# A change to a kernel

A Trainium2 kernel in Tile. Each change is traced through the code before it is run; then its result is given, and at the end why.

## The inputs

From the reference program:

~~~python
D_MODEL = 1024
BATCH = 1
SEQ = 512
DEPTH = 1
HEAD_DIM = 64
RWKV_WIDTH = D_MODEL // 2
RWKV_HEADS = RWKV_WIDTH // HEAD_DIM
DECAY_LORA = 64
ICLR_LORA = 64
RWKV_GN_EPS = 64e-5
NSA_WIDTH = D_MODEL // 4
NSA_HEADS = NSA_WIDTH // HEAD_DIM
N_BRANCH = 3
CMP_BLOCK = 32
CMP_STRIDE = 16
SEL_BLOCK = 64
SEL_TOPK = 16
WINDOW = 512
MEM_LEN = 256
MEM_WIDTH = D_MODEL // 4
MEM_HEADS = 4
MEM_HEAD_DIM = MEM_WIDTH // MEM_HEADS
MIX_WIDTH = RWKV_WIDTH + NSA_WIDTH + MEM_WIDTH
ROPE_THETA = 500000.0
ROPE_DIM = HEAD_DIM // 4
Q_BLOCK = 128
NORM_EPS = 1e-6
NEG_INF = -1e30
FORCE_SCORE = 1e4
RWKV_SIZES = (RWKV_WIDTH, RWKV_WIDTH, RWKV_WIDTH, RWKV_WIDTH, DECAY_LORA, ICLR_LORA)
NSA_SIZES = (NSA_WIDTH, NSA_WIDTH, NSA_HEADS * N_BRANCH) + (HEAD_DIM,) * 6
MEM_SIZES = (MEM_WIDTH, MEM_WIDTH)
RWKV_COLS = sum(RWKV_SIZES)
NSA_COLS = sum(NSA_SIZES)
MEM_COLS = sum(MEM_SIZES)
IN_COLS = RWKV_COLS + NSA_COLS + MEM_COLS
DEPTH_2 = 2
CHUNK = 64
QBLOCK = 128
EPS = 1e-6
SB_DH = 64
def setup_inputs(seed=0):
    out = dict(first_inputs(seed))
    for name, value in second_inputs(seed + 1).items():
        if name != "x":
            out[name + "_2"] = value
    return out
def setup_inputs(seed=0):
    import zlib
    import numpy as np
    out = dict(_drawn_inputs(seed))
    spreads = {}
    factors = {'rwkv_w_up': 8.0,
     'rwkv_k_k': 3.803,
     'rwkv_ln_w': 3.191,
     'rwkv_ln_b': 6.769,
     'nsa_gate_b': 4.463,
     'nsa_out_g': 2.962,
     'mem_out_g': 2.835,
     'ev_norm_2': 3.02,
     'diff_lq1_2': 8.0,
     'diff_subln_2': 5.265,
     'mla_g_cq_2': 8.0,
     'mla_g_ckv_2': 8.0,
     'od_norm_2': 6.231,
     'xa_norm_2': 8.0,
     'xa_mem_norm_2': 8.0,
     'final_norm_2': 2.845}
    for name, (base, spread) in spreads.items():
        noise = np.random.default_rng([zlib.crc32(name.encode()), seed]).standard_normal(out[name].shape)
        drawn = base * np.exp(spread * noise) if base else spread * noise
        out[name] = jnp.asarray(drawn.astype(out[name].dtype))
    for name, factor in factors.items():
        out[name] = (out[name] * factor).astype(out[name].dtype)
    return out
~~~

## The kernel

This version passes the check below. Parts that the changes do not touch are left out, as marked.

~~~python
import math
from collections import namedtuple
from contextlib import ExitStack, contextmanager
import numpy as np
import concourse.bass as bass
import concourse.tile as tile
from concourse import mybir
F32 = mybir.dt.float32
F32R = mybir.dt.float32r
BF16 = mybir.dt.bfloat16
AF = mybir.ActivationFunctionType
ALU = mybir.AluOpType
AX = mybir.AxisListType
P = 128
T = 512
# ... lines 16 to 19 left out
NCH = T // CH
MASKED = -float(2.0 ** 100)
EPS = 1e-6
# ... lines 23 to 28 stand in the diff
        "nsa_cmp_k_w2", "nsa_cmp_v_w1", "nsa_cmp_v_w2", "nsa_gate_b", "nsa_out_g", "mem_norm_g",
        "w_mem_kv", "mem_out_g", "w_out", "norm_final_g", "mem_2", "ev_norm_2", "ev_w_in_2",
        "diff_lq1_2", "diff_lk1_2", "diff_lq2_2", "diff_lk2_2", "diff_subln_2", "mla_g_cq_2",
        "mla_w_uq_2", "mla_g_ckv_2", "mla_w_ukv_2", "ev_w_out_2", "od_norm_2", "sb_w_in_2",
        "sb_w_out_2", "xa_norm_2", "xa_mem_norm_2", "xa_wq_2", "xa_wkv_2", "xa_wo_2", "mlp_norm_2",
        "mlp_w1_2", "mlp_w2_2", "final_norm_2"]
_VECS = [("rwkv_mu", 17), ("rwkv_w0", 4), ("rwkv_a0", 4), ("rwkv_k_k", 4), ("rwkv_k_a", 4),
         ("rwkv_r_k", 4), ("rwkv_ln_w", 4), ("rwkv_ln_b", 4), ("nsa_out_g", 2), ("mem_out_g", 2),
         ("norm_in_g", 8), ("mem_norm_g", 8), ("norm_final_g", 8), ("ev_norm_2", 8), ("od_norm_2", 8),
         ("diff_subln_2", 1), ("mla_g_cq_2", 2), ("mla_g_ckv_2", 1),
         ("xa_norm_2", 16), ("xa_mem_norm_2", 16), ("mlp_norm_2", 16), ("final_norm_2", 8)]
def _tables():
# ... lines 41 to 49 left out
    out["seg"] = np.broadcast_to((np.arange(T) % CH != 0), (P, T)).astype(np.float32)
# ... lines 51 to 53 left out
    u = np.arange(T)[None, :] - 3 * P
    out["dist"] = np.where((np.arange(T)[None, :] - 3 * P) // CH <= p // CH, -np.abs(p - u) * 8.0,
                           MASKED).astype(np.float32)
    blk = 16 * np.arange(32)[None, None, :] + 31
    tt = (np.arange(NT)[None, :, None] * P + np.arange(P)[:, None, None])
    ok = (blk <= tt) & (np.arange(32)[None, None, :] < 31)
    out["cmpmask"] = ok.reshape(P, NT * 32).astype(np.float32)
    def rope(theta, h):
        inv = (np.float32(theta) ** (-np.arange(h, dtype=np.float32) / np.float32(h))).astype(np.float32)
        ang = (np.arange(T, dtype=np.float32)[:, None] * inv[None, :]).astype(np.float32).astype(np.float64)
# ... lines 64 to 66 left out
    out["ropem"] = rope(10000.0, 32)
    return out
def tile_kernel(ctx, tc, a, cst, cols, out, dbg=None):
# ... lines 70 to 76 stand in the diff
    const = ctx.enter_context(tc.tile_pool(name="const", bufs=1))
# ... lines 78 to 87 stand in the diff
        return banks.tile([P, 512], F32, name="psc", tag="psc")
    def ps_f():
        return banks.tile([P, 512], F32, name="psf", tag="psf")
# ... lines 91 to 94 left out
    def ps_x():
        return of(ps_r, ps_c, ps_f)
    def ps_any():
        return of(ps_r, ps_c, ps_f, acc_ps)
    def paged(pool, tag, n):
        return lambda name, dt=F32: pool.tile([P, T], dt, name=name, tag=tag, bufs=n)
    px = paged(pages, "px", 8)
    def pair(name, dt=F32):
        t_ = pages.tile([P, 2, T], dt, name=name, tag="py", bufs=10)
        return t_[:, 0], t_[:, 1]
    role = {}
    def page(kind):
        def new(name, dt=F32):
# ... lines 108 to 115 stand in the diff
        return pair(name, F32R)
    @contextmanager
    def space(name, side, *kinds, wides=0, mem=0):
        with tc.tile_pool(name=name, bufs=1, side=side, reuse_waits="tile") as pool:
            for *ks, n in kinds:
                for k in ks:
                    role[k] = paged(pool, ks[0], n)
            if wides:
                role["wide"] = lambda name: pool.tile([P, 1024], F32, name=name, tag="wide", bufs=wides)
            if mem:
                role["mem"] = lambda name: pool.tile([P, 256], F32, name=name, bufs=1)
            yield
# ... lines 128 to 134 stand in the diff
    K = {}
    def load_const(n, new=pf):
        off, w = cols[n]
        K[n] = new("k_" + n)[:, :w] if w > P else small.tile([P, w], F32, name="k_" + n, bufs=1)
# ... lines 139 to 141 left out
    vec = const.tile([P, nvec], F32, name="vec")
    nc.scalar.dma_start(out=vec, in_=a["vecs"])
    off, w = cols["ident"]
    ident = const.tile([P, P], F32, name="ident")
# ... lines 146 to 152 left out
    ones = const.tile([P, 1], F32, name="ones")
    V.memset(ones, 1.0)
    lam = const.tile([P, 1], F32, name="lam")
# ... lines 156 to 166 stand in the diff
            V.tensor_tensor(out=lo, in0=src, in1=hi.bitcast(F32), op=ALU.subtract)
        else:
            S.activation(hi, src, AF.Copy, scale=scale)
            V.scalar_tensor_tensor(out=lo, in0=src, scalar=scale, in1=hi.bitcast(F32), op0=ALU.mult,
                                   op1=ALU.subtract)
    def wsplit(shape, loads):
        raw = wpool.tile(shape, F32, name="wraw", tag="wraw", bufs=2)
        for sel, src in loads:
            nc.sync.dma_start(out=sel(raw), in_=src)
        hi = wpool.tile(shape, F32R, name="whi", tag="whi", bufs=2)
        lo = wpool.tile(shape, F32R, name="wlo", tag="wlo", bufs=2)
        split(raw, hi, lo)
        return hi, lo
    def wunit(W, k0, nk, c0, w):
        rows = lambda k, n, c, w_: W[k * P:(k + n) * P, c:c + w_].rearrange("(k p) c -> p k c", p=P)
        if isinstance(c0, tuple):
            wh = w // len(c0)
            return wsplit([P, nk, w], [(lambda r, i=i: r[:, :, i * wh:(i + 1) * wh], rows(k0, nk, c, wh))
                                       for i, c in enumerate(c0)])
        return wsplit([P, nk, w], [(lambda r: r, rows(k0, nk, c0, w))])
    def proj_T(W, c0, w, X, evac, N=T, k0=0, bank=acc_ps, pre=()):
        nk = len(X)
# ... lines 189 to 193 left out
        for c, cw in parts:
            nm = cw // P
            accs = [bank() for _ in range(nm)]
            for u in range(0, nk, 4):
                hi, lo = pre[u // 4] if pre else wunit(W, k0 + u, 4, c, cw)
                for m in range(nm):
                    for k in range(4):
                        xh, xl = X[u + k]
# ... lines 202 to 210 left out
    def proj_N(W, c0, w, X, evac, ntok=NT, k0=0, bank=acc_ps):
        nk = len(X)
        for c in range(0, w, 256):
            cw = min(256, w - c)
            units = [wunit(W, k0 + u, 4, c0 + c, cw) for u in range(0, nk, 4)]
            for t in range(ntok):
                acc = bank()
                ts_ = slice(t * P, (t + 1) * P)
                for kk in range(nk):
                    hi, lo = units[kk // 4]
                    xh, xl = X[kk]
# ... lines 222 to 226 left out
    def proj_wide(W, c0, w, X, evac):
        nk = len(X)
        accs = [bank() for bank in (acc_ps, ps_f) for _ in range(2)]
        for u in range(0, nk, 2):
            hi, lo = wunit(W, u, 2, c0, w)
            for t in range(NT):
                ts_ = slice(t * P, (t + 1) * P)
                for k in range(2):
                    xh, xl = X[u + k]
# ... lines 236 to 242 left out
        V.tensor_scalar(dst, src, scale, eps, op0=ALU.mult, op1=ALU.add)
        return G.tensor_tensor(out=dst, in0=dst, in1=mhalf[:, :dst.shape[1]], op=ALU.pow)
    xT = []
    class Norm:
        def __init__(self, gname=None, g0=0, engines=(G,)):
# ... lines 248 to 251 left out
        def square(self, ss, j, x_, engines=None, scale=1.0):
# ... lines 253 to 257 left out
            else:
                sq = psq("sq")
# ... lines 260 to 277 left out
        def broadcast(self, rn):
# ... lines 279 to 281 left out
            rb = prb("rb")
# ... lines 283 to 312 left out
    class Last(Norm):
        def part(self, j):
            V.tensor_scalar(xT[j], xT[j], vcol("final_norm_2", j), None, op0=ALU.mult)
        def finish(self):
            _, rb = super().finish()
# ... lines 318 to 320 left out
    def out_proj(W, X, nm):
        def evac(j, ps):
            V.tensor_tensor(out=xT[j], in0=xT[j], in1=ps, op=ALU.add)
            nm.add(j)
        yield from proj_T(W, 0, D, X, evac, bank=ps_any)
    def softmax_map(ps, E, sm, scale=1.0):
        nm = small.tile([P, 1], F32, name="nm", tag="nm")
        V.tensor_reduce(nm, ps, axis=AX.X, op=ALU.max, negate=True)
        if not isinstance(scale, float) or scale != 1.0:
            V.tensor_scalar(nm, nm, scale, None, op0=ALU.mult)
        S.activation(E, ps, AF.Exp, bias=nm, scale=scale, accum_out=sm)
    def column(name):
        return small.tile([P, 1], F32, name=name, tag=name, bufs=6)
    def times_v(ps, E, n, v, w, eng=None):
# ... lines 335 to 341 left out
    def heads_rs(sq_of, n, dv, eps, new=psq):
        ss = small.tile([P, n], F32, name="nh_ss", tag="nh_ss" + new.__name__)
        sq = new("nh_sq")
# ... lines 345 to 353 left out
    def to_feature(srcs, dst, scale=None, bank=ps_x):
# ... lines 355 to 358 left out
    def stack_q(src, dst, scale=None):
# ... lines 360 to 367 left out
    def stack_v(src, dst, n, scale):
        d4 = dst[:, :n * P].rearrange("p (h s d) -> p h s d", s=2, d=64)
        s3 = src.rearrange("p (h d) -> p h d", d=64)
        S.activation(d4[:, :, 0], s3, AF.Copy, scale=scale)
        V.scalar_tensor_tensor(out=d4[:, :, 1], in0=s3, scalar=scale, in1=d4[:, :, 0].bitcast(F32), op0=ALU.mult,
                               op1=ALU.subtract)
    def whole_v(dst, po, hs, os_):
        S.copy(dst[hs], po[os_])
        V.tensor_tensor(out=dst[hs], in0=po[hs], in1=dst[hs], op=ALU.add)
    def stacked_qk(ps, q, k, lo, t, n, start=True, stop=False):
# ... lines 378 to 380 left out
    held = []
    def hold(job):
        held.append(job)
# ... lines 384 to 386 left out
    def load_x(each=lambda j: None):
        for j in range(KD):
            t_ = px("xT")
# ... lines 390 to 404 stand in the diff
                hm.append((hp[0][:, cs], hp[1][:, cs]))
            if known:
                pass
            elif q == 0:
                S.activation(ss, t_, AF.Square)
            else:
                S.activation(t_, t_, AF.Square)
                G.tensor_tensor(out=ss, in0=ss, in1=t_, op=ALU.add)
            yield
        if known:
            return
        pt = bank()
        for t in range(2):
            for i in range(2):
                PE.matmul(pt[:, t:t + 1], ss[:, 256 * i + t * P:256 * i + (t + 1) * P], ones, start=(i == 0),
                          stop=(i == 1))
        rn = res["rn"] = small.tile([P, 2], F32, name="mrn_" + name, bufs=1)
        rsqrt(rn, pt[:, :2], 1.0 / D, EPS)
# ... lines 423 to 429 stand in the diff
        V.tensor_copy(identb, ident)
        for n in ("causal", "strict", "chunk"):
# ... lines 432 to 436 left out
        for i in (1, 2):
            lql = pe("lam")
            lq, lk = lql[:, :64], lql[:, 64:128]
            for t_, n in ((lq, f"diff_lq{i}_2"), (lk, f"diff_lk{i}_2")):
                src = a[n]
                nc.sync.dma_start(out=t_, in_=bass.AP(tensor=src.tensor, offset=src.offset, ap=[[0, P], [1, 64]]))
# ... lines 443 to 446 left out
            e.append(e_)
        V.tensor_tensor(out=lam, in0=e[0], in1=e[1], op=ALU.subtract)
        V.tensor_scalar(lam, lam, lam_init, None, op0=ALU.add)
    def first_block():
        Y = [None] * KD
        mp, np_, late = {}, {}, []
        with space("first", "left", ("pf", "e", "o", NF - 1), ("vs", 4)), space("yb", "right", ("yb", 4)):
            with space("proj", "right", ("h", 16), ("rb", 1)):
                with space("pu", "left", ("u", 2), wides=1):
                    with space("feat", "left", ("ft", "ss", "sq", 6), ("ft1", 6), ("c", 3)):
                        W, nrm, pre = a["w_in"][0], [], []
                        nm = Norm("norm_in_g", 0, (G, V))
                        def start(j):
                            nm.part(j)
                            if j % 4 == 0:
                                pre.append(wunit(W, j, 4, 2048, 128))
                        load_x(start)
                        h = nm.h
                        def norms():
                            for j in range(KD):
                                nm.square(nm.ss, j, xT[j])
                            nrm.extend(nm.finish())
                        lora = pcs("lora")
                        run(shifted(h, nrm, W, 2048, 128, [lora], [16], norms, pre, ps_f))
                        xT.clear()
# ... lines 472 to 481 stand in the diff
                run(R.chunks())
                run(nsa_proj(h, nrm, W, np_))
                run(memory_q(h, nrm, W, mp))
            with space("att", "right", ("nk", 4), ("e", 4), ("et", 4), ("mo", 6)):
                ng = nsa(np_, late)
# ... lines 487 to 492 stand in the diff
        second_pages()
        nm = Twice("norm_final_g", "ev_norm_2")
        run(out_proj(a["w_out"][0], Y, nm))
        return nm
    def by_row(dst, rb):
        def evac(m, ps):
            V.tensor_tensor(out=dst[m], in0=ps, in1=rb[:, :ps.shape[1]], op=ALU.mult)
        return evac
    def by_token(dst, rn, eng="a"):
        def evac(t, c, w, ps):
            if eng == "a":
                S.activation(dst(t, c, w), ps, AF.Copy, scale=rn[:, t:t + 1])
            else:
                V.tensor_scalar(dst(t, c, w), ps, rn[:, t:t + 1], None, op0=ALU.mult)
        return evac
    def shifted(h, nrm, W, c0, w, dst, mus, before=None, pre=(), bank=acc_ps):
        def evac(m, ps):
            if before:
                before()
            raw = px("raw")
            V.tensor_tensor(out=raw, in0=ps, in1=nrm[1], op=ALU.mult)
            df = px("df")
            G.tensor_tensor(out=df[:, 1:], in0=raw[:, :T - 1], in1=raw[:, 1:], op=ALU.subtract)
            S.mul(df[:, 0:1], raw[:, 0:1], -1.0)
            V.scalar_tensor_tensor(out=dst[m], in0=df, scalar=vcol("rwkv_mu", mus[m]), in1=raw, op0=ALU.mult,
                                   op1=ALU.add)
        yield from proj_T(W, c0, w, h, evac, bank=bank, pre=pre)
    Rwkv = namedtuple("Rwkv", "pairs inverse gates chunks")
    def rwkv(h, nrm, W, lora, Y):
# ... lines 522 to 550 left out
        KB, AR, vs, bo, pc, gt = [], [], [], [], [], []
        def pairs():
# ... lines 553 to 558 left out
            def features(j):
                rT, kT, vT = rkv[j]
                bank, new = ((ps_r, pft), (ps_c, pft1))[j % 2]
# ... lines 562 to 586 left out
                sq = new("ksq")
# ... lines 588 to 598 left out
                kb, ar = (pages.tile([P, NCH, 2, CH], F32, name=n, tag="py", bufs=10) for n in ("kb", "ar"))
# ... lines 600 to 619 left out
                V.tensor_tensor(out=r_, in0=c3(rT), in1=c3(Pb), op=ALU.mult)
                pbn = bank()
# ... lines 622 to 625 left out
                for l_, x_ in ((KB, kb), (AR, ar), (vs, vT), (bo, bon), (pc, pcj)):
                    l_.append(x_)
            run(project(0))
            for j in range(4):
                if j < 3:
                    run(project(j + 1))
                yield from features(j)
        def gates():
            gt.extend(px("gT") for _ in range(4))
# ... lines 635 to 640 stand in the diff
        wk = {}
        def inverse():
            Ld = wide("Ld").rearrange("p (i j) -> p i j", j=32)
# ... lines 644 to 663 left out
            for j in range(4):
                bs = slice(8 * j, 8 * j + 8)
                yb = pyb("Yb").rearrange("p (b x i) -> p b x i", x=2, i=32)
# ... lines 667 to 670 left out
                Lx = page("lx")("Lx")[:, :256].rearrange("p (b t) -> p b t", t=32)
# ... lines 672 to 676 left out
                for hh in range(2):
# ... lines 678 to 680 left out
                    S.activation(yb[q0, :, 1], pl[q0, 1], AF.Copy, scale=-1.0)
                Yb.append(yb.rearrange("p b x i -> p b (x i)"))
        order = [(j + i, g) for j in (0, 2) for g in range(2) for i in range(2)]
        def prep(it):
            j, g = order[it]
            bank = ps_r
# ... lines 687 to 693 stand in the diff
            mask = lambda lo, p_: prm[p_, None, lo:lo + CH].to_broadcast([p_.stop, NB, CH])
            for h_, hs in enumerate(H):
                pk = b4(bank())
# ... lines 697 to 701 left out
            pt = b4(bank())
            for bi, c in enumerate(cs):
                PE.transpose(pt[0:64, bi], c3(vs[j])[:, c], ident)
            S.copy(VS[0:64], pt[0:64])
            yield
            pt = bank()
# ... lines 708 to 737 left out
        def scan(it):
            j, g = order[it]
            MM, Kn, VS, WT, Gn = wk.pop(it)
            bank = ps_c()
# ... lines 742 to 768 left out
            S.copy(ys[j][:, 256 * g:256 * g + 256], bank[:, 256:])
        def close(j):
# ... lines 771 to 774 left out
            yc = pcl("yc")
            V.tensor_tensor(out=c3(yc), in0=y3, in1=mean[:, :, None].to_broadcast([P, NCH, CH]), op=ALU.subtract)
            rs = heads_rs(c3(yc), NCH, CH, 64e-5, pcl)
            V.tensor_tensor(out=c3(yc), in0=c3(yc), in1=rs[:, :, None].to_broadcast([P, NCH, CH]), op=ALU.mult)
            yT = pcl("yT")
            for g_ in range(2):
# ... lines 781 to 783 left out
                for hs in H:
                    V.tensor_scalar(c3(yT)[hs, 4 * g_:4 * g_ + 4], pt[0:64, :, hs], vcol("rwkv_ln_w", j)[hs],
                                    vcol("rwkv_ln_b", j)[hs], op0=ALU.mult, op1=ALU.add)
# ... lines 787 to 793 stand in the diff
        def chunks():
            for it in range(AHEAD):
                yield from prep(it)
            for it in range(8):
                yield from scan(it)
                if it + AHEAD < 8:
                    yield from prep(it + AHEAD)
                if order[it][1]:
                    close(order[it][0])
                    yield
        return Rwkv(pairs, inverse, gates, chunks)
    def gate_silu2(x_, new):
        th = new("th")
        S.activation(th, x_, AF.Tanh, scale=0.5)
        V.scalar_tensor_tensor(out=x_, in0=th, scalar=1.0, in1=x_, op0=ALU.add, op1=ALU.mult)
    def gated_out(o, sg, late, y0, gname, oT):
        for q in range(2):
            pt = ps_f()
            for z in range(4):
                PE.transpose(pt[:, z * P:(z + 1) * P], oT[z % 2][:, (2 * q + z // 2) * P:(2 * q + z // 2 + 1) * P], ident)
# ... lines 814 to 820 stand in the diff
    def gated_nat(o, sg, late, y0, gname):
        for q in range(2):
# ... lines 823 to 829 stand in the diff
    def late_features(late, Y):
        for o, y0, gname in late:
            for i in range(2):
                Y[y0 + i] = ypair("y")
                to_feature([o[t // 2][:, (t % 2) * 256 + i * P:(t % 2) * 256 + (i + 1) * P] for t in range(NT)],
                           Y[y0 + i], vcol(gname, i), ps_f)
# ... lines 836 to 838 left out
    def nsa_proj(h, nrm, W, res):
        q = [pf("nq") for _ in range(2)]
        sg = [pf("nsg") for _ in range(2)]
        kv = [pf("nkv") for _ in range(NT)]
        yield from proj_N(W, 2176, 512, h, by_token(lambda t, c, w: half((q, sg)[c // 256], t), nrm[0]))
        yield from proj_wide(W, 2688, 396, h, by_token(lambda t, c, w: kv[t][:, :w], nrm[0]))
        res.update(q=q, sg=sg, kv=kv)
    def nsa(proj, late):
# ... lines 847 to 852 stand in the diff
        gs = small.tile([P, NT, 4, 3], F32, name="ngs", bufs=1)
        gs2 = gs.rearrange("p t h b -> p t (h b)")
        for t in range(NT):
            V.tensor_tensor(out=gs2[:, t], in0=kv[t][:, 0:12], in1=gb, op=ALU.add)
        S.activation(gs2, gs2, AF.Tanh, scale=0.5)
        V.tensor_scalar(gs2, gs2, 0.5, 0.5, op0=ALU.mult, op1=ALU.add)
        yield
        pt = ps_f()
        for t in range(NT):
            PE.transpose(pt[:, t * P:(t + 1) * P], kv[t][:, 12:140], ident)
        odds = pf("odds")
# ... lines 864 to 870 left out
        for n, r0, w1, w2 in (("k", 0, "nsa_cmp_k_w1", "nsa_cmp_k_w2"), ("v", 64, "nsa_cmp_v_w1", "nsa_cmp_v_w2")):
# ... lines 872 to 882 left out
            ph = ps_f()
# ... lines 884 to 933 left out
        V.tensor_reduce(mx, sc2, axis=AX.X, op=ALU.max)
        V.tensor_tensor(out=sc2, in0=sc2, in1=mx[:, :, None].to_broadcast([P, 16, 32]), op=ALU.subtract)
# ... lines 936 to 939 left out
        V.tensor_reduce(sm, sc2, axis=AX.X, op=ALU.add)
        V.tensor_scalar(sm, sm, 1e-30, None, op0=ALU.max)
        V.reciprocal(sm, sm)
        V.tensor_tensor(out=sm, in0=sm, in1=gs.rearrange("p t h b -> p (t h) b")[:, :, 0], op=ALU.mult)
# ... lines 944 to 946 left out
        for t in range(NT):
# ... lines 948 to 951 left out
            po = ps_f()
# ... lines 953 to 970 left out
        qr = [pnk("nqr", F32R) for i in range(4)]
        q_transposed((qr[:2], qr[2:]), lambda d_, p_: stack_q(p_, d_, 0.125))
        kr = {}
        for n, c0 in (("s", 140), ("w", 268)):
            pt = ps_f()
            for t in range(NT):
                PE.transpose(pt[0:64, t * P:(t + 1) * P], kv[t][:, c0:c0 + 64], ident)
            kr[n] = pgr("nk" + n, pmp)
# ... lines 979 to 981 left out
        yield
        for br, (n, c0) in enumerate((("s", 204), ("w", 332))):
# ... lines 984 to 990 stand in the diff
                    sm = column("sm")
                    softmax_map(ps[:, :n_], E[:, :n_], sm)
# ... lines 993 to 995 left out
                    po = times_v(ps, E, t + 1, lambda k: kv[k][:, c0:c0 + 64], 64,
                                 None)
                    V.scalar_tensor_tensor(out=oat(t)[:, hd], in0=po, scalar=rc, in1=oat(t)[:, hd], op0=ALU.mult,
                                           op1=ALU.add)
                    yield
# ... lines 1001 to 1007 stand in the diff
        vn = [pf("mvn", F32R) for _ in range(2)]
        half_ = lambda t_, i: t_[:, 256 * i:256 * i + 256]
        def k_evac(m, ps):
            kf = pf("mkf")[:, :256]
            V.tensor_tensor(out=kf, in0=ps, in1=mrb[:, :256], op=ALU.mult)
            stack_k(kf, [half_(kh[m], i) for i in range(2)], [half_(kl[m], i) for i in range(2)])
        yield from proj_T(a["w_mem_kv"][0], 0, 256, hm, k_evac, N=256)
        yield from proj_N(a["w_mem_kv"][0], 256, 256, hm, lambda t, c, w, ps: stack_v(ps, vn[t], 4, mrn[:, t:t + 1]),
                          ntok=2)
        res.update(kh=[half_(kh[i // 2], i % 2) for i in range(4)], kl=[half_(kl[i // 2], i % 2) for i in range(4)], vn=vn)
    def memory_q(h, nrm, W, res):
        q = [pmp("mq", F32R) for _ in range(4)]
        gt = [pf("mgt") for _ in range(2)]
        qsc = small.tile([P, NT], F32, name="mqsc", bufs=1)
        V.tensor_scalar(qsc, nrm[0], 0.125, None, op0=ALU.mult)
        yield from proj_T(W, 3084, 256, h, lambda m, ps: stack_q(ps, q[2 * m:2 * m + 2]))
        yield from proj_N(W, 3340, 256, h, by_token(lambda t, c, w: half(gt, t), nrm[0]))
        res.update(q=q, gt=gt, qsc=qsc)
    def memory(proj, late):
# ... lines 1027 to 1032 stand in the diff
            hs = H[hd % 2]
            Es = [pe("mE") for _ in range(2)]
            for t in range(NT):
                ps = ps_f()
                stacked_qk(ps, q[hd], kh[hd], kl[hd], t, 256, stop=True)
                E = half(Es, t)
                sm, rc = column("sm"), column("rc")
                softmax_map(ps[:, :256], E, sm, qsc[:, t:t + 1])
# ... lines 1041 to 1047 stand in the diff
                    PE.transpose(pt[:, t * P:(t + 1) * P], half(Es, t)[:, k * P:(k + 1) * P], ident)
                eh, el = pgr("mET", pet)
                split(pt, eh, el)
                vk = vn[k][:, hd * P:(hd + 1) * P]
                if k:
                    PE.matmul(po[0:64], vk[:, 0:64], el, start=False, stop=False)
                PE.matmul(po, vk, eh, start=k == 0, stop=k == 1)
                if not k:
                    PE.matmul(po[0:64], vk[:, 0:64], el, start=False, stop=False)
                yield
            whole_v(oT[hd // 2], po, hs, H[1 - hd % 2])
        yield from gated_out(o, gt, late, 6, "mem_out_g", oT)
    def rope_natural(src, nh, t, rp):
        co = rp[:, t, None, 0:32].to_broadcast([P, nh, 32])
        si = rp[:, t, None, 32:64].to_broadcast([P, nh, 32])
        tmp = pf("rm").rearrange("p (i h d) -> p i h d", i=4, d=32)
        tm = [tmp[:, i, 0:nh] for i in range(4)]
        x1, x2 = src[:, :, 0:32], src[:, :, 32:64]
        for tt_, (x_, y_), eng in zip(tm, ((x1, co), (x2, si), (x2, co), (x1, si)), (V, V, G, G)):
            eng.tensor_tensor(out=tt_, in0=x_, in1=y_, op=ALU.mult)
        V.tensor_tensor(out=x1, in0=tm[0], in1=tm[1], op=ALU.subtract)
        G.tensor_tensor(out=x2, in0=tm[2], in1=tm[3], op=ALU.add)
    def even_mixer(nm, nxt, kv0):
        W = a["ev_w_in_2"][0]
        rn, rb = nm.finish()
# ... lines 1073 to 1087 left out
        def diff_proj(i):
            def new(n):
                return [x_ for _ in range(n // 2) for x_ in ypair("aqk")] if i else [pf("aqk", F32R) for _ in range(n)]
# ... lines 1091 to 1093 left out
            def evac(m, ps):
                f = pf("af")
                V.tensor_tensor(out=f, in0=ps, in1=rb, op=ALU.mult)
                q = slice(4 * i + 2 * (m % 2), 4 * i + 2 * (m % 2) + 2)
                if m < 2:
                    stack_q(f, Q[q])
                else:
                    stack_k(f, KH[q], KL[q])
# ... lines 1102 to 1140 left out
        def mla_proj():
# ... lines 1142 to 1163 left out
            for hd in range(4):
                acc = acc_ps()
# ... lines 1166 to 1172 left out
            for t in range(NT):
                acc = acc_ps()
# ... lines 1175 to 1194 left out
            for hd in range(4):
                acc = acc_ps()
# ... lines 1197 to 1200 left out
            for t in range(NT):
                acc = acc_ps()
# ... lines 1203 to 1207 left out
        def mla_attention():
            qnT, knT, qr, kr, vn = (L[n] for n in ("qnT", "knT", "qr", "kr", "vn"))
            sc_ = 192.0 ** -0.5
            for hd in range(4):
                o = pot("lo")
                for t in range(NT):
# ... lines 1214 to 1218 left out
                    E = pe("lE")
# ... lines 1220 to 1231 left out
                hold(finish)
        run(diff_proj(0))
        run(diff_attention((0, 1)))
# ... lines 1235 to 1243 stand in the diff
        nx = nxt()
        run(out_proj(a["ev_w_out_2"][0], Y, nx))
        return nx
    def odd_mixer(nm, nxt, kv1):
        W = a["sb_w_in_2"][0]
        rn, rb = nm.finish()
# ... lines 1250 to 1254 left out
        V.tensor_scalar(qsc2, rn, 0.125, None, op0=ALU.mult)
        zero = pcs("zero")
        V.memset(zero, 0.0)
        def sb_proj(gq, R):
            n1, n2 = (pss, psq) if gq % 2 else (pf, pf)
            R["v"] = vn = [(pot if gq % 2 else pf)("svn", F32R) for _ in range(NT)]
            R["k"] = kh = [pf("skh", F32R) for _ in range(4)]
            R["l"] = kl = [n("skl", F32R) for n in (n2, n2, pf, pf)]
# ... lines 1263 to 1271 left out
            bank = acc_ps if gq else ps_any
# ... lines 1273 to 1275 left out
        def sb_attention(gq, R):
            qs, kh, kl, vn = (R[n] for n in "qklv")
            for pr in range(2):
                yf = prb("yf")
                for i in range(2):
                    hs = H[i]
                    po = ps_f()
# ... lines 1283 to 1304 left out
        def times_vt(po, t0, B, v):
            for k0 in range(0, t0 + 2, 2):
# ... lines 1307 to 1311 left out
                eh, el = pet("ETh", F32R), pet("ETl", F32R)
                split(pt[:, :n], eh[:, :n], el[:, :n])
                for k in (k0, k0 + 1):
# ... lines 1315 to 1318 left out
                    if k:
                        PE.matmul(po[0:64, ts_], vk[:, 0:64], el[:, es], start=False, stop=False)
                    PE.matmul(po[:, ts_], vk, eh[:, es], start=k == 0, stop=k == t0 + 1)
                    if not k:
                        PE.matmul(po[0:64, ts_], vk[:, 0:64], el[:, es], start=False, stop=False)
# ... lines 1324 to 1334 stand in the diff
        nx = nxt()
# ... lines 1336 to 1355 stand in the diff
        for z, (n, g, u) in enumerate(units):
# ... lines 1357 to 1363 stand in the diff
                for k in range(4):
                    x_ = hm[4 * u + k]
                    for i, (wi, xi) in enumerate(((0, 0), (0, 1), (1, 0))):
                        l_, r_ = cur[wi][:, k], x_[xi]
                        if n == "k":
                            l_ = l_[:, mc]
                        else:
                            l_, r_ = r_[:, mc], l_
                        PE.matmul(accs[m][:, :256], l_, r_, start=(u == k == i == 0), stop=(u == 1 and k == 3 and i == 2))
                    if k == 1:
                        yield
                if u == 1:
# ... lines 1376 to 1383 stand in the diff
        Y = [None] * KD
        qsc = small.tile([P, NT], F32, name="xqsc", tag="xqsc", bufs=2)
        V.tensor_scalar(qsc, rn, 0.0625, None, op0=ALU.mult)
        def xa_proj(hd, R):
            R["q"] = q = [pgr("xq", pf) for _ in range(2)]
            yield from proj_T(a["xa_wq_2"][i], 256 * hd, 256, h, lambda m, ps: split(ps, *q[m]),
                              bank=acc_ps if hd else ps_any)
# ... lines 1391 to 1397 stand in the diff
                ps = of(ps_r, ps_c)
                for z in range(2):
                    for n, (qi, ki) in enumerate(three):
                        PE.matmul(ps[:, :256], q[z][qi][:, t * P:(t + 1) * P], k_[ki][:, 256 * z:256 * z + 256],
                                  start=z == n == 0, stop=z == 1 and n == 2)
                Es.append(pe("xE"))
# ... lines 1404 to 1409 left out
            for z in range(2):
# ... lines 1411 to 1413 left out
                ET.append(pgr("xET", pet))
                split(pt, *ET[z])
            yield
            for m in range(2):
                po = ps_f()
# ... lines 1419 to 1435 left out
    def mlp(i, nm, nxt):
        rn, rb = nm.finish()
        h = nm.h
        def up(g, F):
            def evac(m, ps):
                s_ = pe("frelu")
                V.scalar_tensor_tensor(out=s_, in0=ps, scalar=0.0, in1=rb, op0=ALU.max, op1=ALU.mult)
                hi, lo = ypair("f")
                S.activation(hi, s_, AF.Square)
                G.tensor_tensor(out=s_, in0=s_, in1=s_, op=ALU.mult)
                V.tensor_tensor(out=lo, in0=s_, in1=hi.bitcast(F32), op=ALU.subtract)
                F.append((hi, lo))
            yield from proj_T(a["mlp_w1_2"][i], g * 1024, 1024, h, evac, bank=ps_any)
        def down(g, F, nx):
            def evac(j, ps):
                V.tensor_tensor(out=xT[j], in0=xT[j], in1=ps, op=ALU.add)
                if nx:
                    nx.add(j)
# ... lines 1454 to 1464 left out
    kvs = [{}, {}]
# ... lines 1466 to 1496 left out
    for n, t_ in _tables().items():
# ... lines 1498 to 1516 left out
~~~

## The check

Each version is built for the chip and then run in the instruction-level simulator with its race detector on. The run must end, and the outputs must be finite and agree with the reference within bounds. A version can fail by a data race, a semaphore race, a deadlock, NaN or inf, wrong values, a read of memory that it has not written, or a refusal by the build. The simulator fills memory that was never written with NaN and refuses most reads of bytes that still belong to an earlier tile. Tile gives a tile its slot at its first write; tiles of one tag take their slots in the order in which the code first writes them, while other ready work may be reordered; a deadlock over slots is found when the kernel is built.

## Change 1, to the kernel above

~~~diff
--- before.py
+++ after.py
@@ -23,6 +23,7 @@
 AHEAD = 2
 CUT = 12
 EARLY, EARLY0 = 30, 30
+EARLY_KV = (0,)
 FF = 4096
 _INS = ["x", "mem", "norm_in_g", "w_in", "rwkv_mu", "rwkv_w0", "rwkv_w_up", "rwkv_a0", "rwkv_a_up",
         "rwkv_k_k", "rwkv_k_a", "rwkv_r_k", "rwkv_ln_w", "rwkv_ln_b", "nsa_cmp_pos", "nsa_cmp_k_w1",
@@ -70,7 +71,7 @@
     nc = tc.nc
     PSUM = bass.MemoryType.PSUM
     V, S, G, PE = nc.vector, nc.scalar, nc.gpsimd, nc.tensor
-    NF, NX = (dbg or {}).get("npg", (17, 24))
+    NF, NX = (dbg or {}).get("npg", (13, 24))
     def tap(name, ap):
         if dbg is not None and name in dbg:
             nc.gpsimd.dma_start(out=dbg[name], in_=ap)
@@ -78,10 +79,17 @@
     small = ctx.enter_context(tc.tile_pool(name="small", bufs=4))
     wpool = ctx.enter_context(tc.tile_pool(name="wpool", bufs=2))
     pages = ctx.enter_context(tc.tile_pool(name="pages", bufs=1))
-    ps_acc = ctx.enter_context(tc.tile_pool(name="ps_acc", bufs=2, space=PSUM))
+    ps_acc = ctx.enter_context(tc.tile_pool(name="ps_acc", bufs=1, space=PSUM))
+    far = ctx.enter_context(tc.tile_pool(name="far", bufs=1, space=bass.MemoryType.DRAM))
     banks = ctx.enter_context(tc.tile_pool(name="banks", bufs=2, space=PSUM))
+    def ps_a():
+        return ps_acc.tile([P, 512], F32, name="acc", tag="acca")
+    def ps_b():
+        return ps_acc.tile([P, 512], F32, name="acc", tag="accb")
+    side = [0]
     def acc_ps():
-        return ps_acc.tile([P, 512], F32, name="acc", tag="acc")
+        side[0] += 1
+        return (ps_a, ps_b)[side[0] % 2]()
     def ps_r():
         return banks.tile([P, 512], F32, name="psr", tag="psr")
     def ps_c():
@@ -108,8 +116,8 @@
             return role[kind](name, dt)
         new.__name__ = kind
         return new
-    pf, ph, pe, pe1, pet, pot, pss, psq, prb, pcs, pvs, pft, pft1, pyb, pwk, pwt, pyn, pcl, pnk, pmp, pmo = map(
-        page, ("pf", "h", "e", "e1", "et", "o", "ss", "sq", "rb", "c", "vs", "ft", "ft1", "yb", "wk", "wt", "yn", "cl", "nk", "mp", "mo"))
+    pf, ph, pe, pe1, pet, pot, pss, psq, prb, pcs, pvs, pft, pft1, pyb, pwk, pwt, pyn, pcl, pnk, pmp, pmo, pxh, pxo = map(
+        page, ("pf", "h", "e", "e1", "et", "o", "ss", "sq", "rb", "c", "vs", "ft", "ft1", "yb", "wk", "wt", "yn", "cl", "nk", "mp", "mo", "xh", "xo"))
     def pgr(name, new):
         return (new(name + "h", F32R), new(name + "l", F32R))
     def ypair(name):
@@ -128,7 +136,7 @@
     def second_pages():
         role.clear()
         ctx.enter_context(space("second", "left", ("pf", NX), ("h", 16), ("e", "e1", 6), ("et", 4), ("o", 4),
-                                ("ss", 4), ("sq", 2), ("rb", 2), ("c", 2), mem=1))
+                                ("ss", 4), ("sq", 2), ("rb", 2), ("c", 2)))
     def wide(name):
         return role["wide"](name)
     H = (slice(0, 64), slice(64, 128))
@@ -156,11 +164,20 @@
     lam_init = 0.8 - 0.6 * math.exp(0.0)
     identb = const.tile([P, P], BF16, name="identb")
     maskb = {n: const.tile([P, P], BF16, name="mb_" + n) for n in ("causal", "strict", "chunk")}
+    memrb = const.tile([P, 256], F32, name="memrb")
     mhalf = const.tile([P, 64], F32, name="mhalf")
     V.memset(mhalf, -0.5)
     def run(g):
         for _ in g:
             pass
+    def stow(src, name):
+        dst = far.tile([P, T], F32, name="far_" + name)
+        nc.sync.dma_start(out=dst, in_=src)
+        return dst
+    def fetch(src, new, name):
+        dst = new(name)
+        nc.sync.dma_start(out=dst, in_=src)
+        return dst
     def split(src, hi, lo, scale=None):
         if scale is None:
             S.copy(hi, src)
@@ -390,15 +407,15 @@
             nc.sync.dma_start(out=t_, in_=a["x"][j * P:(j + 1) * P])
             xT.append(t_)
             each(j)
-    def mem_norm(name, gname, g0, res, bank=acc_ps):
+    def mem_norm(name, gname, g0, res, bank=acc_ps, new=pf):
         known = "rn" in res
-        ss = None if known else pf("mss")
+        ss = None if known else (pf if new is pf else pxo)("mss")
         hm = res["h"] = []
         for q in range(KD // 2):
-            t_ = pf("mT")
+            t_ = (pf if new is pf else pxo)("mT")
             nc.sync.dma_start(out=t_.rearrange("p (k c) -> p k c", k=2),
                               in_=a[name][q * 256:(q + 1) * 256].rearrange("(k p) c -> p k c", p=P))
-            hp = pgr("mh", pf)
+            hp = pgr("mh", new)
             for j in (2 * q, 2 * q + 1):
                 cs = slice(256 * (j % 2), 256 * (j % 2) + 256)
                 split(t_[:, cs], hp[0][:, cs], hp[1][:, cs], vcol(gname, g0 + j))
@@ -423,7 +440,7 @@
         pb = bank()
         for t in range(2):
             PE.transpose(pb[:, t * P:(t + 1) * P], rn[:, t:t + 1].to_broadcast([P, P]), ident)
-        rb = res["rb"] = pf("mrb") if name == "mem" else role["mem"]("mrb")
+        rb = res["rb"] = pf("mrb") if name == "mem" else memrb
         S.copy(rb[:, :256], pb[:, :256])
         yield
     def late_constants():
@@ -472,10 +489,10 @@
                         S.activation(lora[0:64], lora[0:64], AF.Tanh)
                         R = rwkv(h, nrm, W, lora, Y)
                         run(R.pairs())
-                    with space("inv", "left", ("lx", 2), wides=3):
+                    with space("inv", "left", ("lx", 2), ("xh", 8), ("xo", 2), wides=3):
                         run(memory_kv(mp))
                         run(R.inverse())
-                blk = space("blk", "left", ("wk", 8), ("wt", 2), ("yn", 2), ("cl", 4), ("mp", 4))
+                blk = space("blk", "left", ("wk", 4), ("wt", 2), ("yn", 2), ("cl", 5), ("mp", 4), ("xh", 8), ("xo", 3))
                 blk.__enter__()
                 run(R.gates())
                 late_constants()
@@ -487,6 +504,8 @@
                 next(ng)
                 run(memory(mp, late))
                 run(ng)
+                for i in EARLY_KV:
+                    run(cross_kv(i, kvs[i], True))
                 run(late_features(late, Y))
             blk.__exit__(None, None, None)
             load_x()
@@ -635,6 +654,7 @@
             yield from shifted(h, nrm, W, 1536, 512, gt, [12, 13, 14, 15])
             for j in range(4):
                 gate_silu2(gt[j], px)
+                gt[j] = stow(gt[j], "gt")
         St = [None] * 4
         ys = [None] * 4
         Yb = []
@@ -687,7 +707,7 @@
             cs = range(4 * g, 4 * g + 4)
             two = lambda t_: t_.rearrange("p c s t -> p c (s t)")
             h4 = lambda t_: t_.rearrange("p (h b t) -> p h b t", h=2, t=CH)
-            new = (px, pwk, pwk)[it % 3]
+            new = (pwk, px, px)[it % 3]
             MM, Lk, AL = (h4(t_) for t_ in (new("MM"), new("Lk"), pwt("AL")))
             VS, Kn = b4(new("VS")), b4(new("Kn"))
             An, LV, WT, Gn = AL[:, 0], AL[:, 1], Lk[:, 0], Lk[:, 1]
@@ -787,7 +807,7 @@
             bv = pcl("bv")
             V.tensor_tensor(out=bv, in0=vs[j], in1=head_bcast(bo[j], bv, ps_r), op=ALU.mult)
             G.tensor_tensor(out=yT, in0=yT, in1=bv, op=ALU.add)
-            V.scalar_tensor_tensor(out=yT, in0=yT, scalar=0.5, in1=gt[j], op0=ALU.mult, op1=ALU.mult)
+            V.scalar_tensor_tensor(out=yT, in0=yT, scalar=0.5, in1=fetch(gt[j], pcl, "gtb"), op0=ALU.mult, op1=ALU.mult)
             tap(f"y_{j}", yT)
             Y[j] = ypair("y")
             split(yT, Y[j][0], Y[j][1])
@@ -814,7 +834,7 @@
             p3, o3 = (t_.rearrange("p (a c) -> p a c", c=64) for t_ in (pt, o[q]))
             rs = heads_rs(p3, 8, 64, EPS, pf)
             V.tensor_tensor(out=o3, in0=p3, in1=rs[:, :, None].to_broadcast([P, 8, 64]), op=ALU.mult)
-            V.scalar_tensor_tensor(out=o[q], in0=o[q], scalar=0.5, in1=sg[q], op0=ALU.mult, op1=ALU.mult)
+            V.scalar_tensor_tensor(out=o[q], in0=o[q], scalar=0.5, in1=fetch(sg[q], pf, "sgb"), op0=ALU.mult, op1=ALU.mult)
             tap(f"{gname}_{q}", o[q])
         yield
         late.append((o, y0, gname))
@@ -823,7 +843,7 @@
             o3 = o[q].rearrange("p (a c) -> p a c", c=64)
             rs = heads_rs(o3, 8, 64, EPS, pf)
             G.tensor_tensor(out=o3, in0=o3, in1=rs[:, :, None].to_broadcast([P, 8, 64]), op=ALU.mult)
-            V.scalar_tensor_tensor(out=o[q], in0=o[q], scalar=0.5, in1=sg[q], op0=ALU.mult, op1=ALU.mult)
+            V.scalar_tensor_tensor(out=o[q], in0=o[q], scalar=0.5, in1=fetch(sg[q], pf, "sgb"), op0=ALU.mult, op1=ALU.mult)
             tap(f"{gname}_{q}", o[q])
         yield
         late.append((o, y0, gname))
@@ -847,6 +867,7 @@
         qn, sg, kv = proj["q"], proj["sg"], proj["kv"]
         for i in range(2):
             gate_silu2(sg[i], pe)
+            sg[i] = stow(sg[i], "nsg")
         gb = small.tile([P, 12], F32, name="ngb", bufs=1)
         src = a["nsa_gate_b"]
         nc.sync.dma_start(out=gb, in_=bass.AP(tensor=src.tensor, offset=src.offset, ap=[[0, P], [1, 12]]))
@@ -984,7 +1005,7 @@
             for t in range(NT):
                 n_ = (t + 1) * P
                 for hd in range(4):
-                    ps = ps_any()
+                    ps = ps_x()
                     stacked_qk(ps, qr[hd], *kr[n], t, max(n_, 256))
                     PE.matmul(ps[:, t * P:n_], identb, maskb["causal"], start=False, stop=True)
                     E = pe("E")
@@ -1001,7 +1022,7 @@
         yield from gated_nat(o, sg, late, 4, "nsa_out_g")
     def memory_kv(res):
         M = {}
-        yield from mem_norm("mem", "mem_norm_g", 0, M)
+        yield from mem_norm("mem", "mem_norm_g", 0, M, new=pxh)
         hm, mrn, mrb = M["h"], M["rn"], M["rb"]
         kh = [pf("mkh", F32R) for _ in range(2)]
         kl = [pf("mkl", F32R) for _ in range(2)]
@@ -1027,6 +1048,7 @@
         kh, kl, vn, q, gt, qsc = (proj[n] for n in ("kh", "kl", "vn", "q", "gt", "qsc"))
         for i in range(2):
             gate_silu2(gt[i], pe)
+            gt[i] = stow(gt[i], "mgt")
         o = [pmo("mo") for _ in range(2)]
         oT = [pmo("moT") for _ in range(2)]
         for hd in range(4):
@@ -1041,7 +1063,7 @@
                 V.reciprocal(rc, sm)
                 V.tensor_scalar(E, E, rc, None, op0=ALU.mult)
                 yield
-            po = acc_ps()
+            po = ps_a()
             for k in range(2):
                 pt = ps_f()
                 for t in range(NT):
@@ -1235,9 +1257,9 @@
         run(diff_proj(1))
         run(mla_proj())
         run(diff_attention((2, 3)))
-        kv = cross_kv(0, kv0)
+        kv = iter(()) if 0 in EARLY_KV else cross_kv(0, kv0)
         for _ in range(EARLY0):
-            next(kv)
+            next(kv, None)
         run(mla_attention())
         run(kv)
         release()
@@ -1324,11 +1346,11 @@
                 yield
         R = [{} for _ in range(4)]
         run(sb_proj(0, R[0]))
-        kv = cross_kv(1, kv1)
+        kv = iter(()) if 1 in EARLY_KV else cross_kv(1, kv1)
         for gq in range(4):
             if gq == 3:
                 for _ in range(EARLY):
-                    next(kv)
+                    next(kv, None)
             run(sb_attention(gq, R[gq]))
             run(sb_proj(gq + 1, R[gq + 1]) if gq < 3 else kv)
         release()
@@ -1336,20 +1358,25 @@
         run(out_proj(a["sb_w_out_2"][0], Y, nx))
         return nx
     mem2 = {}
-    def cross_kv(i, res):
-        yield from mem_norm("mem_2", "xa_mem_norm_2", 8 * i, mem2)
+    def cross_kv(i, res, early=False):
+        if early:
+            yield from mem_norm("mem_2", "xa_mem_norm_2", 8 * i, mem2, ps_b, pxh)
+        else:
+            yield from mem_norm("mem_2", "xa_mem_norm_2", 8 * i, mem2)
         hm, mrn, mrb = mem2["h"], mem2["rn"], mem2["rb"]
         W = a["xa_wkv_2"][i]
         for n in "kv":
             res[n] = []
         def evac(n, half_, ps):
             if not half_:
-                res[n].append(pf("x" + n))
+                res[n].append((pxo if early else pf)("x" + n))
             dst = res[n][-1][:, 256 * half_:256 * half_ + 256]
             if n == "k":
                 V.tensor_tensor(out=dst, in0=ps, in1=mrb[:, :256], op=ALU.mult)
             else:
                 S.activation(dst, ps, AF.Copy, scale=mrn[:, half_:half_ + 1])
+            if early and half_:
+                res[n][-1] = stow(res[n][-1], "x" + n)
         units = [(n, g, u) for n in "kv" for g in range(4) for u in range(2)]
         load = lambda n, g, u: wunit(W, 4 * u, 4, (n == "v") * D + 256 * g, 256)
         w_ = load(*units[0])
@@ -1357,7 +1384,10 @@
             cur = w_
             if z + 1 < len(units):
                 w_ = load(*units[z + 1])
-            if u == 0:
+            if u == 0 and early:
+                accs = ps_b()
+                accs = [accs[:, :256], accs[:, 256:]]
+            elif u == 0:
                 accs = [acc_ps() for _ in range(2)]
             for m in range(2):
                 mc = slice(m * P, (m + 1) * P)
@@ -1376,8 +1406,6 @@
                     evac(n, m, accs[m][:, :256])
                 yield
     def cross(i, kv, nm, nxt):
-        if not kv:
-            run(cross_kv(i, kv))
         kT, vn = kv["k"], kv["v"]
         rn, rb = nm.finish()
         h = nm.h
@@ -1391,7 +1419,7 @@
         def xa_attention(hd, R):
             q, (k_, v_) = R["q"], (pgr("xs", pot) for _ in range(2))
             for src, dst in ((kT[hd], k_), (vn[hd], v_)):
-                split(src, *dst)
+                split(fetch(src, pf, "xkv") if i in EARLY_KV else src, *dst)
             three = ((0, 0), (0, 1), (1, 0))
             Es = []
             for t in range(NT):
~~~

### Trace

1. The hunks in order.
 - `EARLY_KV = (0,)`, and NF goes 17 → 13, so the "pf" tag of space "first" goes from 16 pages to 12.
 - `ps_acc` becomes bufs=1 with tags "acca" and "accb". `acc_ps` alternates between them. There is a new DRAM pool `far`, bufs=1.
 - New page kinds "xh" and "xo". The "mem" role of "second" goes, and `memrb` [P,256] joins `const`.
 - `stow` (page → `far` tile) and `fetch` (`far` tile → page) are added, both on nc.sync.
 - `mem_norm` takes `new`. `mrb` for mem_2 becomes `memrb`.
 - "inv" gains xh 8, xo 2. "blk" becomes wk 4, cl 5, xh 8, xo 3.
 - `cross_kv(0, kvs[0], True)` runs in space "att".
 - Gates gt, sg and mgt are stowed and fetched later. `prep` uses (pwk, px, px).
 - NSA scores use `ps_x`. The memory `po` uses `ps_a`.
 - The even and odd mixers use an empty iterator for early layers.
 - Early `cross_kv` puts two accumulators in one `ps_b` bank and stows each K and V page. `xa_attention` fetches them.

2. PSUM count. Before: one "acc" tag with 2 slots. After: two tags with 1 slot each, so still two banks. `accs = [bank() for _ in range(nm)]` with nm = 2 calls `acc_ps` twice in a row and gets one of each tag whatever `side[0]` was. `proj_wide` calls it twice as well. No pair can land on one tag. Closed by `(ps_a, ps_b)[side[0] % 2]()`.

3. Early `mem_norm` has bank=ps_b. `pt` is read by `rsqrt(rn, pt[:, :2], ...)`, and `pb` is first written by a transpose that reads rn. Thus the accb slot is released by a read that does not need `pb`. The two column groups in `pt` run one after the other (t=0: i=0,1; then t=1), so the second start clears only bits of a finished sum. No fault.

4. Pages in `mem_norm` with pxh. Four trips of q, two pages each: 8 "xh" pages against 8. In "xo", `mT` 0 takes one slot and `mss` the next. With 2 slots in "inv", `mT` 1 waits for the splits and the Square of trip 0, neither of which needs `mT` 1. With 3 slots in "blk" there is more room. Closed.

5. `memrb`: who writes it before `cross_kv(1)` reads it? The early call for layer 0 finds no "rn" in `mem2`, goes to `S.copy(rb[:, :256], pb[:, :256])`, and stores it in `res["rb"]`. Layer 1 finds "rn" known, returns early and reads the same const tile. That tile is 256 wide, as the read `mrb[:, :256]` needs. Closed.

6. `prep` pages. Each trip takes MM, Lk, VS, Kn from `new`: 4. it=0 uses wk (4 of 4), it=1 and it=2 use px (8 of 8), it=3 uses wk again after `scan(0)`. `prep(2)` comes after `scan(0)` in the code but before `scan(1)`, so all 8 px slots are wanted at once, which fits only when the gate pages have left px. If some gate pages remain, `prep(2)` can still wait for `scan(1)`, which needs nothing of `prep(2)`.

7. When do gate pages leave? `gt[j] = stow(gt[j], "gt")` runs for j = 0..3. Each call does `dst = far.tile([P, T], F32, name="far_" + name)` with no tag, and the pool has bufs=1. Tiles of one default tag share the pool's slots. Whether the default is the variable (`dst`) or the given name ("far_gt"), the four gates have the same one. Could each call get its own storage? The `K[n]` tiles of `load_const` in `small` coexist with bufs=1, but they have distinct names "k_" + n; the four gates do not. So the write of gate 1 must wait until gate 0 is fetched.

8. Does that wait alone close a cycle for gt? Gate 0 is read in `close(0)` after `scan(2)`. Gates 1..3 keep 3 px pages. it=1 takes 4 of the 5 left; it=2 waits for `scan(1)`; then `close(0)` fetches gate 0 and frees the slot. None of these needs gate 1's `far` tile. The printed lines do not force a hang here. For nsg and mgt, `fetch(sg[0])` at q=0 likewise frees the slot for sg[1].

9. The K and V pages of the cross attention. `units` is k g=0..3, then v g=0..3, each u=0,1. At u=1 `evac(n, 0)` and `evac(n, 1)` fill one "xo" page, and `res[n][-1] = stow(res[n][-1], "x" + n)` asks for a `far` tile "far_xk".
 - g=0: page xk0 is written and stowed into the slot.
 - g=1: xk1 takes an "xo" slot. Its stow needs the slot of xk0, whose only reader is `fetch(src, pf, "xkv")` in `xa_attention(0)`, after the first block and the even mixer.
 - g=2, g=3: xk2 and xk3 wait behind xk1 in page order. Three pages, three "xo" slots, all full.
 - v g=0: `ps_b()` is filled, and its evac needs a fourth "xo" page. It cannot get one, so bank accb stays taken.

10. Can reordering get past this? The fetch of xk0 belongs to `cross`, whose input is `nm` after `even_mixer`. Its projections call `acc_ps`, every second time tag "accb" with its one slot. That slot is held by the v g=0 accumulator, which waits for "xo", which waits for the stow of xk1, which waits for the fetch of xk0. The cycle closes without any queue-order assumption. Also, `blk.__exit__` gives the "xo" memory back for `second_pages()`, whose pages the fetch writes. If the default were `dst`, even xk0 would queue behind other stows, and the same xk1 wait remains.

11. Next, the shared bank, taken on its own. `accs = [accs[:, :256], accs[:, 256:]]`, matmul `start=(u == k == i == 0)`. The order is u=0: m=0 (start, then 11 adds), m=1 (start, then 11 adds); u=1: m=0, m=1. The Trainium skill (PSUM) states that `first_mm` clears the written bits of the whole 2 KiB bank over the quadrants written. The m=1 start at u=0 thus clears columns 0..255, and the first matmul of m=0 at u=1 overwrites its first-half sum. Half of each K and V group would lose the contribution of four of its eight k-tiles. On the chip this is a value fault.

12. The remaining places. `next(kv, None)` on an empty iterator is harmless. `if not kv` is dropped, but both layers are filled: layer 0 early, layer 1 by `cross_kv(1, kv1)`. `split(fetch(...))` keeps `src` as it was for layer 1. The `fetch` operands are plain F32 [P, 512] DMAs between DRAM and SBUF, which nc.sync may issue. The space total cannot be formed from the printed lines.

13. Weighing. Two faults stand. The slot cycle over "far_xk" is found at build, before any value is computed. The lost partial sums in `ps_b` would show only if the build got through. The stated sharing rule speaks against that. The forecast is a deadlock, with wrong values as the second candidate.

Verdict before the run: it deadlocks (chance of passing: 3 in 100).

### Result

The version deadlocked.

~~~text
DeadlockException: Deadlock detected!
Tile nkv_2871 (needed by I-3225, InstActivation from kernel.py::523) is waiting for a slot of tag 'pf' of pool 'first' (bufs=12); all of that tag's slots are held by mkh_1118, mkh_1119, mkl_1120, mkl_1121, mvn_1122, mvn_1123, nkv_2869, nkv_2870, nq_2865, nq_2866, nsg_2867, nsg_2868.
Tile psf_3466 (needed by I-3467, InstMatmult from kernel.py::396) is waiting for a slot of tag 'psf' (without tag= or offset=, a tile's tag is its name) of pool 'banks' (bufs=2); all of that tag's slots are held by psf_3107, psf_3108.
Tile whi_4780 (needed by I-4782, InstTensorCopy from kernel.py::183) is waiting for a slot of tag 'whi' (without tag= or offset=, a tile's tag is its name) of pool 'wpool' (bufs=2); all of that tag's slots are held by whi_3313, whi_3319.
Tile acc_3375 (needed by I-3376, InstMatmult from kernel.py::240) is waiting for a slot of tag 'accb' of pool 'ps_acc' (bufs=1); all of that tag's slots are held by acc_3323.
Tile wraw_4815 (needed by I-4816, InstDMACopy from kernel.py::192) is waiting for a slot of tag 'wraw' (without tag= or offset=, a tile's tag is its name) of pool 'wpool' (bufs=2); all of that tag's slots are held by wraw_4778, wraw_4784.
Tile acc_3401 (needed by I-3402, InstMatmult from kernel.py::240) is waiting for a slot of tag 'acca' of pool 'ps_acc' (bufs=1); all of that tag's slots are held by acc_3349.
If the tiles on a line above must be live at the same time, raise bufs= for their tag or give some of them another tag.
  line 1541, in kernel: with tile.TileContext(nc, schedule_with_timeline_sim=True) as tc, ExitStack() as ctx:
~~~

## Why change 1 failed

Another version passed the same check. Against the failing version (the hunks that bear on the fault; 3 others are left out):

~~~diff
--- before.py
+++ after.py
@@ -71,7 +72,7 @@
     nc = tc.nc
     PSUM = bass.MemoryType.PSUM
     V, S, G, PE = nc.vector, nc.scalar, nc.gpsimd, nc.tensor
-    NF, NX = (dbg or {}).get("npg", (13, 24))
+    NF, NX = (dbg or {}).get("npg", (17, 24))
     def tap(name, ap):
         if dbg is not None and name in dbg:
             nc.gpsimd.dma_start(out=dbg[name], in_=ap)
@@ -489,19 +490,20 @@
                         S.activation(lora[0:64], lora[0:64], AF.Tanh)
                         R = rwkv(h, nrm, W, lora, Y)
                         run(R.pairs())
-                    with space("inv", "left", ("lx", 2), ("xh", 8), ("xo", 2), wides=3):
+                    with space("inv", "left", ("lx", 2), wides=3):
                         run(memory_kv(mp))
                         run(R.inverse())
-                blk = space("blk", "left", ("wk", 4), ("wt", 2), ("yn", 2), ("cl", 5), ("mp", 4), ("xh", 8), ("xo", 3))
+                blk = space("blk", "left", ("wk", 4), ("wt", 2), ("yn", 2), ("cl", 4), ("mp", 4))
                 blk.__enter__()
                 run(R.gates())
                 late_constants()
                 run(R.chunks())
                 run(nsa_proj(h, nrm, W, np_))
                 run(memory_q(h, nrm, W, mp))
-            with space("att", "right", ("nk", 4), ("e", 4), ("et", 4), ("mo", 6)):
+            with space("att", "right", ("nk", 4), ("e", 4), ("et", 4), ("mo", 4), ("xh", 8), ("xo", 2)):
                 ng = nsa(np_, late)
-                next(ng)
+                for _ in range(NSA0):
+                    next(ng)
                 run(memory(mp, late))
                 run(ng)
                 for i in EARLY_KV:
@@ -862,12 +864,12 @@
         kv = [pf("nkv") for _ in range(NT)]
         yield from proj_N(W, 2176, 512, h, by_token(lambda t, c, w: half((q, sg)[c // 256], t), nrm[0]))
         yield from proj_wide(W, 2688, 396, h, by_token(lambda t, c, w: kv[t][:, :w], nrm[0]))
+        for i in range(2):
+            gate_silu2(sg[i], pe)
+            sg[i] = stow(sg[i], "nsg")
         res.update(q=q, sg=sg, kv=kv)
     def nsa(proj, late):
         qn, sg, kv = proj["q"], proj["sg"], proj["kv"]
-        for i in range(2):
-            gate_silu2(sg[i], pe)
-            sg[i] = stow(sg[i], "nsg")
         gb = small.tile([P, 12], F32, name="ngb", bufs=1)
         src = a["nsa_gate_b"]
         nc.sync.dma_start(out=gb, in_=bass.AP(tensor=src.tensor, offset=src.offset, ap=[[0, P], [1, 12]]))
@@ -1399,11 +1400,13 @@
                             l_ = l_[:, mc]
                         else:
                             l_, r_ = r_[:, mc], l_
-                        PE.matmul(accs[m][:, :256], l_, r_, start=(u == k == i == 0), stop=(u == 1 and k == 3 and i == 2))
+                        PE.matmul(accs[m][:, :256], l_, r_, start=(u == k == i == 0 and not (early and m)),
+                                  stop=(u == 1 and k == 3 and i == 2 and (m == 1 or not early)))
                     if k == 1:
                         yield
-                if u == 1:
-                    evac(n, m, accs[m][:, :256])
+                if u == 1 and (m or not early):
+                    for m_ in range(2) if early else (m,):
+                        evac(n, m_, accs[m_][:, :256])
                 yield
     def cross(i, kv, nm, nxt):
         kT, vn = kv["k"], kv["v"]
~~~

Pool "first" gives tag "pf" `NF - 1` slots, and `NF` fell from 17 to 13, so 16 became 12. The code makes these pages live together: `mkh` 2, `mkl` 2, `mvn` 2 (held until `memory`), `nq` 2, `nsg` 2 and `nkv` 4, which is 14, and `memory_q` then asks for 2 `mgt` pages more. The message lists exactly the first twelve as holders, with `nkv_2871` waiting.

The `nsg` pages leave only through `gate_silu2(sg[i], pe)` and `stow` inside `nsa`. There `pe` comes from space "att", opened on the right after "proj" closes. Likely its memory waits for the `h` pages, which the remaining projections still read. Those projections need `nkv` evacuated, so the wait closes on itself. `psf_3107` and `psf_3108` are likely the `ps_f` half of `proj_wide`'s accumulators; the other lines likely follow from the same stall.

The repair restores `NF` to 17: 16 slots hold the 14 pages. It also moves the `nsg` gate and stow into `nsa_proj`, where role "e" is still the "pf" tag, so the two pages leave before `memory_q` takes `mgt`. This is a cure. The original kernel was protected by its 16 slots. The deciding rule, that in an SBUF or PSUM pool a tag's live tiles cannot exceed its bufs, comes from the message.

On a chip. The build stops while the instructions are being ordered, so no program exists and nothing reaches a chip.

The trace in hindsight. The outcome was reached by a wrong cause. Step 1 noted 16 to 12, but no step counted the "pf" pages: 14 are needed before `mgt` is even asked for.
Step 7, "the write of gate 1 must wait until gate 0 is fetched": false. No printed hunk of the passing version changes `stow`, and there the four "xk" pages are stowed under one name before any is fetched, with only 2 "xo" slots.
Steps 9 and 10, "xk2 and xk3 wait behind xk1" and "The cycle closes": false. The passing version shows the same stows in `cross_kv` and gives "xo" only 2 slots.
Step 13, "The slot cycle over "far_xk" is found at build": false. No `far` tile appears in the message.
Step 7 guessed at the DRAM pool's slots. Step 8's `far` wait fell with it.
Step 11's lost sums rest on the PSUM page and are not run. The passing version lacks that fault: no start for m=1, evacuation after both halves.

To carry over. When a change cuts a shared page tag's bufs and moves tiles out to DRAM, list the pages live at the fullest point and check that the stow meant to free them can run before that point, including the space its scratch page comes from.
